# A change to a kernel

A Trainium2 kernel in raw Bass. Each change is traced through the code before it is run; then its result is given, and at the end why.

## The inputs

From the reference program:

~~~python
D_MODEL = 2048
BATCH = 1
SEQ = 512
DEPTH = 1
CHUNK = 64
SSM_WIDTH = D_MODEL // 2
SSM_GROUP = 16
N_SSM_GROUPS = SSM_WIDTH // SSM_GROUP
SSM_STATE = 64
DT_MIN = 1e-3
DT_MAX = 1e-1
HEAD_DIM = 64
N_HEADS = (D_MODEL // 2) // HEAD_DIM
N_KV_HEADS = max(1, N_HEADS // 8)
Q_PER_KV = N_HEADS // N_KV_HEADS
ATTN_WIDTH = N_HEADS * HEAD_DIM
KV_WIDTH = N_KV_HEADS * HEAD_DIM
WINDOW = 128
WINDOW_CHUNKS = WINDOW // CHUNK
KEY_BLOCK = WINDOW_CHUNKS * CHUNK
D_FF = -(-8 * D_MODEL // (3 * 256)) * 256
OFF_U = 0
OFF_Q = OFF_U + SSM_WIDTH
OFF_K = OFF_Q + ATTN_WIDTH
OFF_V = OFF_K + KV_WIDTH
OFF_GA = OFF_V + KV_WIDTH
OFF_GB = OFF_GA + D_MODEL
IN_WIDTH = OFF_GB + D_MODEL
RMS_EPS = 1e-6
NEG_INF = -1e30
kernel_name = 'hybrid_s5_swa_sink_chunk_encoder'
_drawn_inputs = setup_inputs
def setup_inputs(seed: int = 0) -> dict:
    key = jax.random.key(seed)
    ks = jax.random.split(key, 24)
    f32 = jnp.float32
    def nrm(k, shape, scale):
        return jax.random.normal(k, shape, f32) * scale
    nl, g, p, c = DEPTH, N_SSM_GROUPS, SSM_STATE, SSM_GROUP
    n_idx = jnp.arange(p, dtype=f32)
    return {
        'x': nrm(ks[0], (BATCH, SEQ, D_MODEL), 1.0),
        'norm1_g': 1.0 + nrm(ks[1], (nl, D_MODEL), 0.01),
        'w_in': nrm(ks[2], (nl, D_MODEL, IN_WIDTH), D_MODEL ** -0.5),
        'lam_re': -0.5 + nrm(ks[3], (nl, g, p), 0.01),
        'lam_im': math.pi * n_idx + nrm(ks[4], (nl, g, p), 0.01),
        'log_dt': jax.random.uniform(ks[5], (nl, g), f32, math.log(DT_MIN), math.log(DT_MAX)),
        'b_re': nrm(ks[6], (nl, g, p, c), c ** -0.5),
        'b_im': nrm(ks[7], (nl, g, p, c), c ** -0.5),
        'c_re': nrm(ks[8], (nl, g, c, p), p ** -0.5),
        'c_im': nrm(ks[9], (nl, g, c, p), p ** -0.5),
        'd_skip': nrm(ks[10], (nl, g, c), 1.0),
        'w_glu': nrm(ks[11], (nl, SSM_WIDTH, SSM_WIDTH), SSM_WIDTH ** -0.5),
        'b_glu': nrm(ks[12], (nl, SSM_WIDTH), 0.01),
        'sinks': nrm(ks[13], (nl, N_HEADS), 1.0),
        'w_a': nrm(ks[14], (nl, SSM_WIDTH, D_MODEL), SSM_WIDTH ** -0.5),
        'w_b': nrm(ks[15], (nl, ATTN_WIDTH, D_MODEL), ATTN_WIDTH ** -0.5),
        'w_o': nrm(ks[16], (nl, D_MODEL, D_MODEL), D_MODEL ** -0.5),
        'norm2_g': 1.0 + nrm(ks[17], (nl, D_MODEL), 0.01),
        'w_gate': nrm(ks[18], (nl, D_MODEL, D_FF), D_MODEL ** -0.5),
        'w_up': nrm(ks[19], (nl, D_MODEL, D_FF), D_MODEL ** -0.5),
        'w_down': nrm(ks[20], (nl, D_FF, D_MODEL), D_FF ** -0.5),
        'normf_g': 1.0 + nrm(ks[21], (D_MODEL,), 0.01),
    }
def setup_inputs(seed=0):
    import zlib
    import numpy as np
    out = dict(_drawn_inputs(seed))
    spreads = {}
    factors = {'norm1_g': 8.0,
     'lam_re': 64.0,
     'b_re': 2.934,
     'b_im': 2.974,
     'c_re': 2.954,
     'c_im': 2.958,
     'b_glu': 60.434,
     'sinks': 3.484,
     'norm2_g': 31.38,
     'normf_g': 30.548}
    for name, (base, spread) in spreads.items():
        noise = np.random.default_rng([zlib.crc32(name.encode()), seed]).standard_normal(out[name].shape)
        drawn = base * np.exp(spread * noise) if base else spread * noise
        out[name] = __import__('jax').numpy.asarray(drawn.astype(out[name].dtype))
    for name, factor in factors.items():
        out[name] = (out[name] * factor).astype(out[name].dtype)
    return out
~~~

## The kernel

This version passes the check below. Parts that the changes do not touch are left out, as marked.

~~~python
import math
from contextlib import ExitStack
import numpy as np
import concourse.bass as bass
from concourse import mybir
F32 = mybir.dt.float32
F32R = mybir.dt.float32r
ACT = mybir.ActivationFunctionType
ALU = mybir.AluOpType
AX = mybir.AxisListType
P = 128
D = 2048
T = 512
TT = T // P
KT = D // P
HALF = 1024
HT = HALF // P
IN_W = 6400
OFF_Q, OFF_K, OFF_V, OFF_GATE = 1024, 2048, 2176, 2304
DFF = 5632
UNIT = KT * P
NG, GC, NS = 64, 16, 64
L = 8
M = T // L
GP = NG // 2
GB = 8
SCAN = 7
NBLK = GP // GB
# ... lines 29 to 31 left out
KEYS = 128
FB, FT = 4, 11
DK = [4, 4, 3]
NB = D // 512
EPS = 1e-6
# ... lines 37 to 42 left out
U_GATE = 18
U_GLU = 50
U_AB = 54
U_O = 70
U_FF = 86
FB_UNITS = 2 * FT + NB * len(DK)
U_END = U_FF + FB * FB_UNITS
class Chain:
    def __init__(self, eng, sem):
        self.eng, self.sem, self.base, self.n, self.saved = eng, sem, 0, 0, []
    def count(self, ins):
        ins.then_inc(self.sem, 1)
# ... lines 55 to 64 left out
def build(nc, x, norm1_g, w_in, lam_re, lam_im, log_dt, b_re, b_im, c_re, c_im, d_skip, w_glu, b_glu,
# ... lines 66 to 68 left out
    with ctx:
# ... lines 70 to 80 left out
        act_hi = at("act_hi", [P, KT, T], 48, F32R)
        act_lo = at("act_lo", [P, KT, T], 80, F32R)
        ident = at("ident", [P, P], 112)
        vec_t = at("vec_t", [P, 48], 112.5)
        b_half = at("b_half", [P, HT], 112.6875)
        stat = at("stat", [P, 4, TT], 112.71875)
# ... lines 87 to 93 left out
        ssq_p = at("ssq_p", [P, 2, TT], 113)
        a8 = at("a8", [P, 2, 2, GP], 113.5)
        A = 114
        xt = at("xt", [P, TT, D], A)
        x1 = at("x1", [P, TT, D], A)
# ... lines 99 to 140 left out
        zz = at("zz", [P, HT, T], A + 64)
# ... lines 142 to 146 left out
        xn = at("xn", [P, TT, D], A + 32)
# ... lines 148 to 152 left out
        xg = at("xg", [P, TT, D], 48)
        bank = [ctx.enter_context(nc.psum_tensor(f"bank{i}", [P, 512], F32)) for i in range(8)]
# ... lines 155 to 159 left out
        x_here = [sem(f"x_here{t}") for t in range(TT)]
# ... lines 161 to 163 left out
        ssq_ready, var_ready = sem("ssq_ready"), sem("var_ready")
        root_ready, rstd_ready = sem("root_ready"), sem("rstd_ready")
        xa_ready = sem("xa_ready")
        xn_ready = sem("xn_ready")
        tr_done = sem("tr_done")
# ... lines 169 to 187 left out
        y_arg, y_tanh, zz_ready = sem("y_arg"), sem("y_tanh"), sem("zz_ready")
        zhi_ready, zlo_ready = sem("zhi_ready"), sem("zlo_ready")
# ... lines 190 to 194 left out
        xres_here, normf_here = sem("xres_here"), sem("normf_here")
        tok_done = sem("tok_done")
        tok_free = sem("tok_free")
# ... lines 198 to 200 left out
        by_g_ready = sem("by_g_ready")
        out_ready, out_st = sem("out_ready"), sem("out_st")
# ... lines 203 to 206 left out
        x_v = x[0].rearrange("(t p) n -> p t n", p=P)
# ... lines 208 to 210 left out
        def arrived(q, p):
            return 16 * q + 16
# ... lines 213 to 216 left out
        def _(sp):
# ... lines 218 to 221 left out
            for t in range(TT):
                sp.dma_start(xt[:, t, :], x_v[:, t, :]).then_inc(x_here[t], 16)
            def load(u, p, src, dst, first=False):
                if not first:
                    sp.wait_ge(lo_ready, u - 1)
                sp.dma_start(dst, src).then_inc(raw_here[p], 16)
            def load_in(b, first=False):
                cols = [b * P, b * P + NBLK * P, b * (2 * P) + OFF_Q, b * (2 * P) + (OFF_Q + P)]
# ... lines 230 to 261 left out
            with sp.Fori(0, 8) as j:
                for i in range(2):
                    cols = bass.ds(j * (2 * P) + i * P, P)
                    load(U_AB + 2 * j + i, i, wa_v[:, :, cols], slot(raw, i, P)[:, 0:HT])
                    sp.dma_start(slot(raw, i, P)[:, HT:KT], wb_v[:, :, cols]).then_inc(raw_here[i], 16)
# ... lines 267 to 281 left out
            sp.wait_ge(out_st, 16 * TT)
        @block.gpsimd
        def _(pool):
            own = Chain(pool, pool_own)
            pool.wait_ge(x_here[TT - 1], 16)
# ... lines 287 to 327 left out
            v.tensor_tensor(b_sb[:, 1], b_sb[:, 1], t0, ALU.add).then_inc(b_scaled, 1)
# ... lines 329 to 377 left out
            pool.wait_ge(zz_ready, HT)
# ... lines 379 to 383 left out
            with pool.Fori(1, 8) as j:
                for i in range(2):
                    pool.wait_ge(mrg_ready, 2 * j + i - 1)
                    apart(pool)
# ... lines 388 to 394 stand in the diff
            for n in range(NB):
                cols = slice(512 * n, 512 * n + 512)
                for t in range(TT):
                    pool.wait_ge(tok_free, 4 + NB * TT * FB + TT * n + t + 1)
                    pool.tensor_tensor(xg[:, t, cols], x1[:, t, cols], normf[:, cols], ALU.mult
                                       ).then_inc(by_g_ready, 1)
        @block.scalar
        def _(act):
            run = nc.scalar.activation
            def hi(q, p, here, n=UNIT):
                act.wait_ge(raw_here[p], here)
                act.wait_ge(units_done, 2 * q + (p + 1))
# ... lines 407 to 424 stand in the diff
                act.dma_start(vec_raw[r0:r0 + n, :], v.rearrange("(k p) -> k p", p=P)).then_inc(const_here, 16)
            act.dma_start(sink_raw[:, :], sinks[0].partition_broadcast(P)).then_inc(const_here, 16)
            act.wait_ge(dt_here, 48)
            run(dt_r[:, :], dt_r[:, :], ACT.Exp).then_inc(dt_exp, 1)
            act.wait_ge(mag_arg, 1)
            run(lam[:, 2], lam[:, 2], ACT.Exp).then_inc(mag_ready, 1)
            act.wait_ge(ang_ready, 1)
            run(lam[:, 5], lam[:, 4], ACT.Sin, scale=0.5)
# ... lines 433 to 449 stand in the diff
                    if first and i == 0:
                        for e in (2, 3, 0, 1):
                            act.wait_ge(par_t, 2 + (e + 2) % 4)
                            run((b_sb if e < 2 else c_sb)[:, e % 2].rearrange("p g c -> p c g"),
                                bank[2 + e][:, :].rearrange("p (c g) -> p c g", g=GP), ACT.Copy).then_inc(par_out, 1)
                    run(u_p[:, i].rearrange("p s m -> p m s"), bank[i][:, :].rearrange("p (m s) -> p m s", s=L),
                        ACT.Copy).then_inc(read_out, 1)
                step(2)
                run(q_t[:, 2 * b, :], bank[0][:, :], ACT.Copy).then_inc(read_out, 1)
                for e in range(4):
                    act.wait_ge(bint_done, 4 * b + (e + 1))
                    run(bin_t[:, e // 2, 4 * (e % 2):4 * (e % 2) + 4, :],
                        bank[2 + e][:, :].rearrange("p (g w) -> p g w", w=P), ACT.Copy).then_inc(bint_ready, 1)
# ... lines 463 to 467 left out
                for e in range(2):
                    run(k_row[:, 4 * e:4 * e + 4, 7 * GC:], bank[6 + e][0:GP, :].rearrange("p (g w) -> p g w", w=P),
                        ACT.Copy).then_inc(krow_ready, 1)
                step(3)
                run(q_t[:, 2 * b + 1, :], bank[1][:, :], ACT.Copy).then_inc(read_out, 1)
                act.wait_ge(x_done, b + 1)
                for r in range(2):
                    run(state[:, :, r, bass.ds(b * GB, GB)].rearrange("p m g -> p g m"),
                        bank[2 + r][:, :].rearrange("p (g m) -> p g m", m=M), ACT.Copy).then_inc(state_in, 1)
# ... lines 477 to 482 left out
            run(k_pad[0:64, 0, CH:], bank[0][0:64, :], ACT.Copy).then_inc(kv_ev, 1)
            run(k_pad[64:P, 1, CH:], bank[0][64:P, :], ACT.Copy).then_inc(read_out, 1)
# ... lines 485 to 489 left out
            hi(9, 0, arrived(9, 0))
            unit_done(8, 1)
            run(v_t[:, CH:], bank[1][:, :], ACT.Copy).then_inc(read_out, 1)
            def load_y(t):
                h, b = t // NBLK, t % NBLK
                if t == 0:
                    act.wait_ge(y_stored, 16 * L * NBLK)
                elif t >= 2:
                    act.wait_ge(zz_ready, t - 1)
# ... lines 499 to 504 stand in the diff
                    hi(q0 + (i + 1) // 2, (i + 1) % 2, arrived(q0 + (i + 1) // 2, 0))
                    if z is not None:
                        if z + i == 0:
                            load_y(0)
# ... lines 509 to 514 stand in the diff
                    act.wait_ge(read_out, 4 * n + (U_GATE + i + 3))
                    act.dma_start(gate_s[4 * n + i], gate_o[:, i % 2, :]).then_inc(gate_st[i % 2], 16)
                    if z is not None:
                        act.wait_ge(y_arg, z + i + 1)
                        run(g_v[:, i % 2, :], g_v[:, i % 2, :], ACT.Tanh, scale=GELU_C).then_inc(y_tanh, 1)
                gate(0)
                act.wait_ge(scores_done, n + 1)
                run(v_c[:, :], bank[6][:, 0:P], ACT.Copy).then_inc(vc_ready, 1)
                act.wait_ge(neg_ready, n + 1)
                for j in range(PAIRS):
                    run(prob[:, j, :], score[:, j, :], ACT.Exp, bias=neg_max[:, j:j + 1], accum_out=den[:, j:j + 1])
                run(sink_e[:, :], sink_e[:, :], ACT.Exp).then_inc(exps, 1)
# ... lines 527 to 542 left out
            def y_part(b, h):
                act.wait_ge(y_done, 2 * b + (h + 1))
                run(y_sb[:, h], bank[7][:, :].rearrange("p (g m) -> p g m", m=M), ACT.Copy).then_inc(y_ev, 1)
            gates(0, first=True)
            with act.Fori(1, CH_Y) as n:
                gates(n)
            with act.Fori(CH_Y, CH_Z) as n:
# ... lines 550 to 558 stand in the diff
                run(yb_hi[:, 4 * e:4 * e + 4, :], q_t[:, 4 * e:4 * e + 4, :], ACT.Copy).then_inc(ybhi_ready, 1)
            for i in range(2):
                act.wait_ge(gate_st[i], 16 * 16)
            for i in range(4):
                u = U_GLU + i
                if i > 0:
                    hi((u + 1) // 2, (u + 1) % 2, arrived((u + 1) // 2, 0) + (16 if u + 1 == U_AB else 0))
# ... lines 566 to 572 left out
                for e in range(2):
                    n = 2 * i + e
                    act.wait_ge(glu_m, n + 1)
                    run(ya_hi[:, n, :], g_v[:, e, :], ACT.Copy, scale=0.25).then_inc(yahi_ready, 1)
            def merge(j, last=False):
                q = U_AB // 2 + j
                for i in range(2):
                    if i == 0:
                        hi(q, 1, 32 * j + (arrived(U_AB // 2, 1) + 16))
                    elif last:
                        hi(q + 1, 0, arrived(q + 1, 0) + 128)
                    else:
                        hi(q + 1, 0, 32 * j + (arrived(U_AB // 2, 0) + 48))
                    act.wait_ge(mrg_ready, 2 * j + (i + 1))
                    run(act_hi[:, 2 * j + i, :], mrg[:, i, :], ACT.Copy, scale=0.5).then_inc(mhi_ready, 1)
            with act.Fori(0, 7) as j:
                merge(j)
# ... lines 590 to 615 stand in the diff
                            q = q0 + FT + 3 * n + (u + 1) // 2
# ... lines 617 to 644 stand in the diff
        def _(dve):
            v = nc.vector
            own = Chain(dve, dve_own)
            def lo(u, p, n=UNIT):
# ... lines 649 to 666 stand in the diff
                v.tensor_scalar(lam[:, 3, h], lam[:, 1, h], dt_r[:, h:h + 1], None, ALU.mult)
            for h in range(2):
                ins = v.tensor_scalar(lam[:, 2, h], lam[:, 0, h], dt_r[:, h:h + 1], None, ALU.mult)
            ins.then_inc(mag_arg, 1)
            dve.wait_ge(mag_arg, 1)
            own(v.tensor_scalar(lam[:, 4], lam[:, 3], 1.0 / (2.0 * math.pi), ROUND, ALU.mult, ALU.add))
            own(v.tensor_scalar(lam[:, 7], lam[:, 4], -ROUND, None, ALU.add))
            for part in TWO_PI:
                own(v.scalar_tensor_tensor(lam[:, 3], lam[:, 7], -part, lam[:, 3], ALU.mult, ALU.add))
# ... lines 676 to 682 left out
            own(v.tensor_scalar(lam[:, 3], lam[:, 8], -1.0, None, ALU.add))
            own(v.tensor_tensor(lam[:, 4], lam[:, 0], lam[:, 0], ALU.mult))
            own(v.tensor_tensor(lam[:, 5], lam[:, 1], lam[:, 1], ALU.mult))
            own(v.tensor_tensor(lam[:, 4], lam[:, 4], lam[:, 5], ALU.add))
            own(v.reciprocal(lam[:, 12], lam[:, 4]))
            for out_, (i0, i1), (i2, i3), op in ((10, (3, 0), (9, 1), ALU.add), (11, (9, 0), (3, 1), ALU.subtract)):
# ... lines 689 to 691 left out
                ins = v.tensor_tensor(lam[:, out_], lam[:, 7], lam[:, 12], ALU.mult)
                if out_ == 10:
                    own(ins)
# ... lines 695 to 707 stand in the diff
            dve.wait_ge(const_here, 80)
# ... lines 709 to 715 stand in the diff
                    return tile[:, r, bass.ds(b * GB, GB), :]
                def pw(r, l0, n):
                    return powers[:, l0:l0 + n, r, bass.ds(b * GB, GB)].rearrange("p l g -> p g l")
                def product(out_, a, ar, pr, n, l0):
# ... lines 720 to 726 stand in the diff
                else:
                    dve.wait_ge(k_done, b)
                    dve.wait_ge(tab_stored, 48 * b)
# ... lines 730 to 733 left out
                own(v.tensor_tensor(cout[:, 0], cout[:, 0], ct, ALU.subtract))
                own(product(ct, c_sb, 1, 0, L + 1, 0))
                own(product(cout[:, 1], c_sb, 0, 1, L + 1, 0))
                v.scalar_tensor_tensor(cout[:, 1].rearrange("p g l c -> p (g l c)"),
                                       cout[:, 1].rearrange("p g l c -> p (g l c)"), -1.0, tmp[:, :],
                                       ALU.mult, ALU.subtract).then_inc(tab_c, 1)
# ... lines 740 to 753 left out
                v.tensor_tensor(b_in[:, 1], b_in[:, 1], bt, ALU.add).then_inc(tab_b, 1)
# ... lines 755 to 770 left out
            def gelu_arg(t):
                i = t % 2
                dve.wait_ge(yin_here[i], 32 * (t // 2 + 1))
                own(v.scalar_tensor_tensor(y_in[:, i, :], u_in[:, i, :], vec_t[:, 32 + t:33 + t], y_in[:, i, :],
                                           ALU.mult, ALU.add))
                own(v.tensor_tensor(g_v[:, i, :], y_in[:, i, :], y_in[:, i, :], ALU.mult))
                own(v.tensor_scalar(g_v[:, i, :], g_v[:, i, :], 0.044715, 1.0, ALU.mult, ALU.add))
                v.tensor_tensor(g_v[:, i, :], g_v[:, i, :], y_in[:, i, :], ALU.mult).then_inc(y_arg, 1)
            def gelu(t):
                i = t % 2
                dve.wait_ge(y_tanh, t + 1)
                v.scalar_tensor_tensor(zz[:, t, :].rearrange("p (m t) -> p t m", t=L),
# ... lines 783 to 788 stand in the diff
                    lo(u0 + i + 1, (i + 1) % 2)
                    if z is not None:
                        if i > 0:
# ... lines 792 to 798 left out
                for e in range(2):
                    own(v.tensor_tensor(score[:, 4 * e:4 * e + 4, :],
                                        bank[2 + e][:, :].rearrange("p (j w) -> p j w", w=KEYS),
                                        bias[:, 4 * e:4 * e + 4, :], ALU.add))
                if first:
# ... lines 804 to 806 left out
                own(v.tensor_tensor(sink_e[:, :], sink[:, :], row_max[:, :], ALU.subtract))
# ... lines 808 to 810 left out
                own(v.tensor_tensor(den[:, :], den[:, :], sink_e[:, :], ALU.add))
                own(v.reciprocal(den[:, :], den[:, :]))
                v.tensor_tensor(prob[:, :, :], prob[:, :, :], den[:, :].unsqueeze(2).to_broadcast([P, PAIRS, KEYS]),
# ... lines 814 to 819 stand in the diff
                if z is not None:
                    gelu(z + 3)
            attend(0, True)
            with dve.Fori(1, CH_Z) as n:
                own.enter(n - 1, 7)
                attend(n)
# ... lines 826 to 835 stand in the diff
                part = slice(4 * e, 4 * e + 4)
                v.tensor_tensor(yb_lo[:, part, :], q_t[:, part, :], yb_hi[:, part, :].bitcast(F32), ALU.subtract
                                ).then_inc(yblo_ready, 1)
            for i in range(2):
                dve.wait_ge(gate_st[i], 16 * 16)
            for i in range(4):
                u = U_GLU + i
                if i > 0:
                    lo(u + 1, (u + 1) % 2)
                for e in range(2):
# ... lines 846 to 850 left out
                    v.scalar_tensor_tensor(g_v[:, e, :], g_v[:, e, :], 1.0, zz[:, n, :], ALU.add, ALU.mult
                                           ).then_inc(glu_m, 1)
                for e in range(2):
                    n = 2 * i + e
# ... lines 855 to 860 stand in the diff
                    u = 2 * j + (U_AB + i)
                    lo(u + 1, (i + 1) % 2)
                    dve.wait_ge(gin_here[i], 32 * j + 32)
                    dve.wait_ge(units_done, u + 3)
                    own(v.scalar_tensor_tensor(mrg[:, i, :], gate_in[:, i, 0, :], 1.0, bank[i][:, :],
                                               ALU.add, ALU.mult))
                    v.scalar_tensor_tensor(gate_in[:, i, 1, :], gate_in[:, i, 1, :], 1.0, bank[2 + i][:, :],
                                           ALU.add, ALU.mult).then_inc(read_out, 1)
                    dve.wait_ge(read_out, u + 3)
                    v.tensor_tensor(mrg[:, i, :], mrg[:, i, :], gate_in[:, i, 1, :], ALU.add).then_inc(mrg_ready, 1)
                    dve.wait_ge(mhi_ready, 2 * j + (i + 1))
                    v.scalar_tensor_tensor(act_lo[:, 2 * j + i, :], mrg[:, i, :], 0.5,
                                           act_hi[:, 2 * j + i, :].bitcast(F32), ALU.mult, ALU.subtract
                                           ).then_inc(mlo_ready, 1)
                own.leave(8, 2)
            def add_tile(t, n, w, done):
                if t < TT - 1:
                    dve.wait_ge(tok_done, 3 * done + (t + 1))
                else:
                    dve.wait_ge(units_done, w)
                cols = bass.ds(n * 512, 512)
                v.tensor_tensor(x1[:, t, cols], x1[:, t, cols], bank[4 + t][:, :], ALU.add).then_inc(tok_free, 1)
# ... lines 883 to 917 stand in the diff
                    lo(2 * j + u0 + 2, 0)
                    dve.wait_ge(units_done, 2 * j + u0 + 4)
                    dve.wait_ge(ff_read, t + 2)
                    v.tensor_tensor(ff_m[:, :], ff_m[:, :], bank[1][:, :], ALU.mult).then_inc(up_read, 1)
                    dve.wait_ge(up_read, t + 2)
                    dve.wait_ge(ffhi_ready, t + 1)
# ... lines 924 to 929 stand in the diff
                            x_ = 3 * i + e
                            if not (very_last and x_ == 5):
                                lo(6 * n + (x_ + 1) + u0 + 2 * FT, (x_ + 1) % 2, DK[2] * 512 if e == 1 else UNIT)
                        c = 2 * n + i
                        w, done = 6 * n + (3 * i + 3 + 2) + u0 + 2 * FT, f * NB + 2 * n + (i + NB)
# ... lines 935 to 941 stand in the diff
                    down(0)
                    down(1, True)
# ... lines 944 to 950 stand in the diff
        def _(pe):
            mm = nc.tensor.matmul
            def three(out_, a_hi, a_lo, b_hi, b_lo, first, last):
                mm(out_, a_hi, b_hi, start=first, stop=False)
                mm(out_, a_hi, b_lo, start=False, stop=False)
                return mm(out_, a_lo, b_hi, start=False, stop=last)
            def unit_here(u):
                pe.wait_ge(lo_ready, u + 1)
            def tile_unit(u, p, out_):
                unit_here(u)
                for k in range(KT):
                    ins = three(out_, slot(w_hi, p, P)[:, k], slot(w_lo, p, P)[:, k], act_hi[:, k], act_lo[:, k],
                                k == 0, k == KT - 1)
                ins.then_inc(units_done, 1)
# ... lines 965 to 988 stand in the diff
            for i in range(4):
                ins = nc.tensor.transpose(bank[0][:, i * GP:(i + 1) * GP],
                                          lam[:, 8 + i].rearrange("g h p -> g (h p)"), ident[0:GP, 0:GP])
            ins.then_inc(par_t, 1)
            pe.wait_ge(const_here, 80)
# ... lines 994 to 1000 stand in the diff
                for c in range(GC):
                    if i < 2:
                        src = par[:, i].rearrange("g h (p c) -> g (h p) c", c=GC)[:, :, c]
                    else:
                        src = par[:, i].rearrange("g a n -> g (a n)")[:, c * P:(c + 1) * P]
                    ins = nc.tensor.transpose(bank[2 + i][:, c * GP:(c + 1) * GP], src, ident[0:GP, 0:GP])
                ins.then_inc(par_t, 1)
            def mixer_inputs(b, first=False):
                for i in range(3):
                    if not (first and i == 0):
                        in_unit(4 * b + i, i % 2)
                pe.wait_ge(tab_b, b + 1)
                for e in range(4):
                    for g in range(4):
                        ins = nc.tensor.transpose(bank[2 + e][:, g * P:(g + 1) * P],
                                                  b_in[:, e // 2, 4 * (e % 2) + g].rearrange("p l c -> p (l c)"),
                                                  ident[:, :])
                    ins.then_inc(bint_done, 1)
                for g in range(GB):
                    for r in range(2):
                        ins = mm(bank[6 + g // 4][0:GP, (g % 4) * P:(g % 4 + 1) * P], bb_pad[:, r, g, :],
                                 cout[:, r, g, 0:L, :].rearrange("p l c -> p (l c)"), start=r == 0, stop=r == 1)
                ins.then_inc(k_done, 1)
# ... lines 1024 to 1026 left out
                for h in range(2):
                    for g in range(GB):
                        for r in range(2):
                            ins = mm(bank[2 + r][64 * h:64 * h + 64, g * M:(g + 1) * M],
                                     bin_t[:, r, g, 64 * h:64 * h + 64], u2[:, GB * h + g, :], start=True, stop=True)
                ins.then_inc(x_done, 1)
# ... lines 1033 to 1037 left out
            def gates(n, y=None):
                u0 = 4 * n + U_GATE
# ... lines 1040 to 1042 left out
                for j in range(PAIRS):
                    for e in range(2):
                        rows = slice(64 * e, 64 * e + 64)
                        ins = mm(bank[2 + j // 4][rows, (j % 4) * KEYS:(j % 4 + 1) * KEYS], q_c[rows, j, :],
                                 k_c[rows, j // 4, :], start=True, stop=True)
                ins.then_inc(scores_done, 1)
# ... lines 1049 to 1053 left out
                for j in range(PAIRS):
                    ins = nc.tensor.transpose(bank[4 + j // 4][:, (j % 4) * P:(j % 4 + 1) * P], prob[:, j, :],
                                              ident[:, :])
                    if j % 4 == 3:
                        ins.then_inc(pt_done, 1)
# ... lines 1059 to 1063 left out
                for kv in range(2):
                    for e in range(2):
                        ins = mm(bank[6][64 * e:64 * e + 64, 256 * kv:256 * kv + 256], v_c[:, 64 * kv:64 * kv + 64],
                                 prob_t[:, 4 * kv:4 * kv + 4, 64 * e:64 * e + 64], start=True, stop=True)
                ins.then_inc(pv_done, 1)
            def y_part(b, h):
# ... lines 1070 to 1075 left out
                for g in range(GB):
# ... lines 1077 to 1079 left out
                    ins = mm(o, cy[rows, 1, g, :], st_c[rows, 1, g, :], start=False, stop=True)
                ins.then_inc(y_done, 1)
# ... lines 1082 to 1087 left out
            for i in range(4):
# ... lines 1089 to 1091 left out
                for k in range(HT):
                    if i == 0:
                        pe.wait_ge(zlo_ready, k + 1)
                    for e in range(2):
                        cols = slice(e * P, (e + 1) * P)
                        ins = three(bank[2 * e + p][:, :], slot(w_hi, p, 256)[:, k, cols],
                                    slot(w_lo, p, 256)[:, k, cols], act_hi[:, k], act_lo[:, k], k == 0, k == HT - 1)
                ins.then_inc(units_done, 1)
            pe.wait_ge(yblo_ready, 2)
            with pe.Fori(0, 8) as j:
                for i in range(2):
# ... lines 1103 to 1105 left out
                    for e, (a_hi, a_lo) in ((1, (yb_hi, yb_lo)), (0, (ya_hi, ya_lo))):
                        if e == 0:
                            pe.wait_ge(yalo_ready, HT)
                        for k in range(HT):
                            ins = three(bank[2 * e + i][:, :], slot(w_hi, i, P)[:, HT * e + k],
                                        slot(w_lo, i, P)[:, HT * e + k], a_hi[:, k], a_lo[:, k], k == 0, k == HT - 1)
                    ins.then_inc(units_done, 1)
            def tok_unit(u, p, kt0, kn, s_hi, s_lo, first, last, w):
                unit_here(u)
                for t in range(TT):
                    if first:
                        pe.wait_ge(tok_free, w + (t + 1))
                    for k in range(kn):
                        toks = slice(t * P, (t + 1) * P)
                        ins = three(bank[4 + t][:, :], s_hi[:, kt0 + k, toks], s_lo[:, kt0 + k, toks],
                                    slot(w_hi, p, 512)[:, k], slot(w_lo, p, 512)[:, k],
                                    first and k == 0, last and k == kn - 1)
                    if t == TT - 1:
                        ins.then_inc(units_done, 1)
                    elif last:
                        ins.then_inc(tok_done, 1)
            with pe.Fori(0, NB) as n:
# ... lines 1128 to 1134 stand in the diff
                if not first:
                    pe.wait_ge(ff_read, f * FT + j + 1)
                    tile_unit(2 * j + u0, 0, bank[0][:, :])
                pe.wait_ge(up_read, f * FT + j + 1)
                tile_unit(2 * j + u0 + 1, 1, bank[1][:, :])
            def ff_down(f):
                u0 = f * FB_UNITS + U_FF
                with pe.Fori(0, 2) as n:
                    for i in range(2):
                        for e in range(3):
                            x_ = 3 * i + e
                            pe.wait_ge(fflo_ready, f * FT + min(4 * e + 4, FT))
# ... lines 1147 to 1163 left out
    return np.ascontiguousarray(b.transpose(1, 2, 0, 3).reshape(P, PAIRS, KEYS), dtype=np.float32)
# ... lines 1165 to 1179 left out
~~~

## The check

Each version is built for the chip and then run in the instruction-level simulator with its race detector on. The run must end, and the outputs must be finite and agree with the reference within bounds. A version can fail by a data race, a semaphore race, a deadlock, NaN or inf, wrong values, a read of memory that it has not written, or a refusal by the build. The simulator fills memory that was never written with NaN and refuses most reads of bytes that still belong to an earlier tile.

## Change 1, to the kernel above

~~~diff
--- before.py
+++ after.py
@@ -388,7 +388,8 @@
                     for e in range(2):
                         pool.dma_start(gate_in[:, i, e, :], gate_s[2 * j + (16 * e + i)]).then_inc(gin_here[i], 16)
             pool.wait_ge(units_done, 2 + U_O)
-            pool.dma_start(x1[:, :, :], x_v).then_inc(xres_here, 16)
+            for t in range(TT):
+                pool.dma_start(x1[:, t, :], x_v[:, t, :]).then_inc(xres_here, 16)
             pool.wait_ge(mlo_ready, KT)
             pool.dma_start(normf[:, :], normf_g.partition_broadcast(P)).then_inc(normf_here, 16)
             pool.wait_ge(normf_here, 16)
@@ -407,18 +408,26 @@
                 run(w_hi[:, p, 0:n], raw[:, p, 0:n], ACT.Copy).then_inc(hi_ready, 1)
             def unit_done(q, p):
                 act.wait_ge(units_done, 2 * q + (p + 3))
-            def square(src, t):
-                run(act_lo[:, 4 * t:4 * t + 4, :].rearrange("p k n -> p (k n)"), src[:, t, :], ACT.Square,
-                    accum_out=stat[:, 0, t:t + 1]).then_inc(ssq_ready, 1)
-            def transposed(c, g0):
+            def square(src, t, cols, scratch, sums):
+                run(scratch, src[:, t, cols], ACT.Square, accum_out=sums[:, t:t + 1]).then_inc(ssq_ready, 1)
+            def early_squares(c, src, scratch):
+                for t in range(TT):
+                    act.wait_ge(tok_free, 4 + NB * TT * (FB if c == 2 else 0) + TT * (NB - 2) + t + 1)
+                    square(src, t, slice(0, D - 512), scratch[:, t, 0:D - 512], ssq_p[:, 0])
+            def norm_tile(c, t, dst, done):
+                act.wait_ge(var_ready, TT * c + t + 1)
+                run(stat[:, 2, t:t + 1], stat[:, 1, t:t + 1], ACT.Sqrt).then_inc(root_ready, 1)
+                act.wait_ge(rstd_ready, TT * c + t + 1)
+                src = x1 if c == 1 else dst
+                run(dst[:, t, HALF:], src[:, t, HALF:], ACT.Copy, scale=stat[:, 3, t:t + 1]).then_inc(done, 1)
+            def transposed(c, g0, q, here):
                 for k in range(KT):
                     act.wait_ge(tr_done, c * KT + k + 1)
                     run(act_hi[:, k, :], bank[1 + k % 7][:, :], ACT.Copy, scale=vec_t[:, g0 + k:g0 + k + 1]
                         ).then_inc(nhi_ready, 1)
-            def roots(c):
-                act.wait_ge(var_ready, c + 1)
-                run(stat[:, 2, :], stat[:, 1, :], ACT.Sqrt).then_inc(root_ready, 1)
-                act.wait_ge(rstd_ready, c + 1)
+                    if k == KT // 2:
+                        hi(q, 1, here)
+            scratch = act_lo[:, :, :].rearrange("p (t k) n -> p t (k n)", t=TT)
             act.dma_start(ident[:, :], ident_c[:, :]).then_inc(ident_here, 16)
             for r0, v, n in ((0, norm1_g[0], KT), (16, norm2_g[0], KT),
                              (32, d_skip[0].rearrange("g c -> (g c)"), HT), (40, b_glu[0], HT)):
@@ -433,17 +442,16 @@
             run(lam[:, 6], lam[:, 4], ACT.Sin).then_inc(sin_ready, 1)
             for t in range(TT):
                 act.wait_ge(x_here[t], 16)
-                square(xt, t)
-            roots(0)
-            for t in (2, 3):
-                run(xt[:, t, HALF:], xt[:, t, HALF:], ACT.Copy, scale=stat[:, 3, t:t + 1]).then_inc(xn_ready, 1)
+                square(xt, t, slice(0, D), scratch[:, t], stat[:, 0])
+                norm_tile(0, t, xt, xn_ready)
             hi(0, 0, arrived(0, 0))
             act.wait_ge(vec_ready, 1)
             run(b_half[:, :], vec_t[:, 40:48], ACT.Copy, scale=0.5).then_inc(read_out, 2)
-            transposed(0, 0)
+            transposed(0, 0, 0, arrived(0, 1))
             def mixer_inputs(b, first):
                 def step(i):
-                    hi(2 * b + (i + 1) // 2, (i + 1) % 2, arrived(2 * b + (i + 1) // 2, 0))
+                    if not (first and i == 0):
+                        hi(2 * b + (i + 1) // 2, (i + 1) % 2, arrived(2 * b + (i + 1) // 2, 0))
                     unit_done(2 * b + i // 2, i % 2)
                 for i in range(2):
                     step(i)
@@ -499,6 +507,10 @@
                 for dst, src in ((y_in, y_s), (u_in, u_s)):
                     act.dma_start(dst[:, t % 2, :], src[b, h * P:(h + 1) * P].rearrange("c t m -> c (t m)")
                                   ).then_inc(yin_here[t % 2], 16)
+            def z_hi(tiles):
+                for n in tiles:
+                    act.wait_ge(zz_ready, n + 1)
+                    run(act_hi[:, n, :], zz[:, n, :], ACT.Copy, scale=0.5).then_inc(zhi_ready, 1)
             def gates(n, first=False, y=None, z=None):
                 q0 = 2 * n + U_GATE // 2
                 def gate(i):
@@ -509,6 +521,8 @@
                         if z + i + 1 < HT:
                             load_y(z + i + 1)
                     unit_done(q0 + i // 2, i % 2)
+                    if z == HT - 4 and i == 3:
+                        z_hi((0, 1))
                     if not (first and i < 2):
                         act.wait_ge(gate_st[i % 2], 32 * n + 16 * (i // 2))
                     run(gate_o[:, i % 2, :], bank[i % 2][:, :], ACT.Tanh, scale=0.5).then_inc(read_out, 1)
@@ -550,9 +564,7 @@
                 gates(n, y=n - CH_Y)
             for n in range(CH_Z, NCH):
                 gates(n, z=4 * (n - CH_Z))
-            for n in range(HT):
-                act.wait_ge(zz_ready, n + 1)
-                run(act_hi[:, n, :], zz[:, n, :], ACT.Copy, scale=0.5).then_inc(zhi_ready, 1)
+            z_hi(range(2, HT))
             hi(U_GLU // 2, 1, arrived(U_GLU // 2, 1))
             act.wait_ge(yb_ready, NCH)
             for e in range(2):
@@ -590,26 +602,34 @@
             merge(7, last=True)
             def here(q):
                 return 16 * q + (16 + 128)
-            with act.Fori(0, NB) as n:
+            def out_block(n, last=False):
                 for i in range(4):
                     q = 2 * n + (U_O + i + 1) // 2
                     hi(q, (i + 1) % 2, here(q))
+                    if last and i == 2:
+                        early_squares(1, x1, xn)
+            with act.Fori(0, NB - 1) as n:
+                out_block(n)
+            out_block(NB - 1, last=True)
             for t in range(TT):
                 act.wait_ge(tok_free, 4 + (NB - 1) * TT + t + 1)
-                square(x1, t)
-            roots(1)
-            for t in (2, 3):
-                run(xn[:, t, :], x1[:, t, :], ACT.Copy, scale=stat[:, 3, t:t + 1]).then_inc(xn_ready, 1)
-            transposed(1, KT)
-            def ff_block(f, last=False):
+                square(x1, t, slice(D - 512, D), xn[:, t, D - 512:], ssq_p[:, 1])
+                norm_tile(1, t, xn, xn_ready)
+            transposed(1, KT, U_FF // 2, here(U_FF // 2))
+            def ff_block(f, first=False, last=False):
                 q0 = f * (FB_UNITS // 2) + U_FF // 2
-                with act.Fori(0, FT) as j:
-                    hi(q0 + j, 1, here(q0 + j))
+                def tiles(j, first=False):
+                    if not first:
+                        hi(q0 + j, 1, here(q0 + j))
                     unit_done(q0 + j, 0)
                     run(ff_t[:, :], bank[0][:, :], ACT.Tanh, scale=0.5).then_inc(ff_tanh, 1)
                     hi(q0 + j + 1, 0, here(q0 + j + 1))
                     act.wait_ge(up_read, f * FT + j + 2)
                     run(m_hi[:, j, :], ff_m[:, :], ACT.Copy, scale=0.5).then_inc(ffhi_ready, 1)
+                if first:
+                    tiles(0, first=True)
+                with act.Fori(1 if first else 0, FT) as j:
+                    tiles(j)
                 def down(n, very_last=False):
                     for u in range(6):
                         if not (very_last and u == 5):
@@ -617,28 +637,21 @@
                             full = u % 3 != 1
                             hi(q, (u + 1) % 2, here(q), UNIT if full else DK[2] * 512)
                         if very_last and u == 2:
-                            for t in range(TT):
-                                act.wait_ge(tok_free, 4 + NB * TT * (FB + 1) - 2 * TT + t + 1)
-                                run(act_lo[:, 4 * t + 4 - 3:4 * t + 4, :].rearrange("p k n -> p (k n)"),
-                                    x1[:, t, 0:D - 512], ACT.Square, accum_out=ssq_p[:, 0, t:t + 1]
-                                    ).then_inc(ssq_ready, 1)
+                            early_squares(2, x1, scratch)
                 if last:
                     down(0)
                     down(1, True)
                 else:
                     with act.Fori(0, 2) as n:
                         down(n)
-            with act.Fori(0, FB - 1) as f:
+            ff_block(0, first=True)
+            with act.Fori(1, FB - 1) as f:
                 ff_block(f)
             ff_block(FB - 1, last=True)
             for t in range(TT):
                 act.wait_ge(tok_free, 4 + NB * TT * (FB + 1) - TT + t + 1)
-                run(act_lo[:, t, :], x1[:, t, D - 512:], ACT.Square, accum_out=ssq_p[:, 1, t:t + 1]
-                    ).then_inc(ssq_ready, 1)
-                act.wait_ge(var_ready, 2 + t + 1)
-                run(stat[:, 2, t:t + 1], stat[:, 1, t:t + 1], ACT.Sqrt).then_inc(root_ready, 1)
-                act.wait_ge(rstd_ready, 2 + t + 1)
-                run(xg[:, t, HALF:], xg[:, t, HALF:], ACT.Copy, scale=stat[:, 3, t:t + 1]).then_inc(out_ready, 1)
+                square(x1, t, slice(D - 512, D), scratch[:, t, D - 512:], ssq_p[:, 1])
+                norm_tile(2, t, xg, out_ready)
                 act.wait_ge(out_ready, 2 * t + 2)
                 act.dma_start(out_v[:, t, :], xg[:, t, :]).then_inc(out_st, 16)
         @block.vector
@@ -649,18 +662,30 @@
                 dve.wait_ge(hi_ready, u + 1)
                 v.tensor_tensor(w_lo[:, p, 0:n], raw[:, p, 0:n], w_hi[:, p, 0:n].bitcast(F32), ALU.subtract
                                 ).then_inc(lo_ready, 1)
-            def transposed(c, g0):
+            def transposed(c, g0, u):
                 for k in range(KT):
                     dve.wait_ge(nhi_ready, c * KT + k + 1)
                     v.scalar_tensor_tensor(act_lo[:, k, :], bank[1 + k % 7][:, :], vec_t[:, g0 + k:g0 + k + 1],
                                            act_hi[:, k, :].bitcast(F32), ALU.mult, ALU.subtract
                                            ).then_inc(nlo_ready, 1)
-            def rstd(c):
-                dve.wait_ge(ssq_ready, TT * (c + 1))
-                v.tensor_scalar(stat[:, 1, :], stat[:, 0, :], 1.0 / D, EPS, ALU.mult, ALU.add).then_inc(var_ready, 1)
-                dve.wait_ge(root_ready, c + 1)
-                v.reciprocal(stat[:, 3, :], stat[:, 2, :]).then_inc(rstd_ready, 1)
-                dve.wait_ge(rstd_ready, c + 1)
+                    if k == KT // 2:
+                        lo(u, 1)
+            def norm_tile(c, t, dst, done):
+                if c == 0:
+                    dve.wait_ge(ssq_ready, t + 1)
+                else:
+                    dve.wait_ge(ssq_ready, TT * 2 * c + t + 1)
+                    own(v.tensor_tensor(stat[:, 0, t:t + 1], ssq_p[:, 0, t:t + 1], ssq_p[:, 1, t:t + 1], ALU.add))
+                v.tensor_scalar(stat[:, 1, t:t + 1], stat[:, 0, t:t + 1], 1.0 / D, EPS, ALU.mult, ALU.add
+                                ).then_inc(var_ready, 1)
+                dve.wait_ge(root_ready, TT * c + t + 1)
+                if c == 2:
+                    dve.wait_ge(by_g_ready, NB * TT - TT + t + 1)
+                v.reciprocal(stat[:, 3, t:t + 1], stat[:, 2, t:t + 1]).then_inc(rstd_ready, 1)
+                dve.wait_ge(rstd_ready, TT * c + t + 1)
+                src = x1 if c == 1 else dst
+                v.tensor_scalar(dst[:, t, 0:HALF], src[:, t, 0:HALF], stat[:, 3, t:t + 1], None, ALU.mult
+                                ).then_inc(done, 1)
             dve.wait_ge(dt_here, 48)
             dve.wait_ge(dt_exp, 1)
             for h in range(2):
@@ -695,13 +720,8 @@
             ins.then_inc(af_ready, 1)
             dve.wait_ge(par_t, 1)
             v.tensor_copy(ab_f[:, :, :], bank[0][:, 0:4 * GP].rearrange("p (k g) -> p k g", g=GP)).then_inc(par_out, 1)
-            rstd(0)
             for t in range(TT):
-                v.tensor_scalar(xt[:, t, 0:HALF], xt[:, t, 0:HALF], stat[:, 3, t:t + 1], None, ALU.mult
-                                ).then_inc(xa_ready, 1)
-            for t in (0, 1):
-                v.tensor_scalar(xt[:, t, HALF:], xt[:, t, HALF:], stat[:, 3, t:t + 1], None, ALU.mult
-                                ).then_inc(xn_ready, 1)
+                norm_tile(0, t, xt, xa_ready)
             lo(0, 0)
             dve.wait_ge(units_done, 2)
             v.tensor_copy(vec_t[:, :], bank[7][:, 0:48]).then_inc(vec_ready, 1)
@@ -709,7 +729,7 @@
             for e in range(2):
                 v.tensor_copy(sink[64 * e:64 * e + 64, :], sink_raw[64 * e:64 * e + 64, e::2])
             dve.wait_ge(vec_ready, 1)
-            transposed(0, 0)
+            transposed(0, 0, 1)
             own(v.memset(bb_pad[:, :, :, :], 0.0))
             def tables(b, first):
                 def blk(tile, r):
@@ -720,7 +740,8 @@
                     shape = [P, GB, n, GC]
                     return v.tensor_tensor(out_, blk(a, ar).unsqueeze(2).to_broadcast(shape),
                                            pw(pr, l0, n).unsqueeze(3).to_broadcast(shape), ALU.mult)
-                lo(4 * b + 1, 1)
+                if not first:
+                    lo(4 * b + 1, 1)
                 if first:
                     dve.wait_ge(par_out, 5)
                     dve.wait_ge(powers_ready, 1)
@@ -783,6 +804,11 @@
                                        g_v[:, i, :].rearrange("p (t m) -> p t m", t=L), 1.0,
                                        y_in[:, i, :].rearrange("p (t m) -> p t m", t=L), ALU.add, ALU.mult
                                        ).then_inc(zz_ready, 1)
+            def z_lo(tiles):
+                for n in tiles:
+                    dve.wait_ge(zhi_ready, n + 1)
+                    v.scalar_tensor_tensor(act_lo[:, n, :], zz[:, n, :], 0.5, act_hi[:, n, :].bitcast(F32),
+                                           ALU.mult, ALU.subtract).then_inc(zlo_ready, 1)
             def attend(n, first=False, z=None):
                 u0 = 4 * n + U_GATE
                 def lo_gelu(i):
@@ -814,6 +840,8 @@
                                 ALU.mult).then_inc(prob_ready, 1)
                 lo_gelu(2)
                 lo_gelu(3)
+                if z == HT - 4:
+                    z_lo((0, 1))
                 dve.wait_ge(pv_done, n + 1)
                 v.tensor_scalar(q_t[:, :, bass.ds(n * CH, CH)], bank[6][:, :].rearrange("p (j w) -> p j w", w=CH),
                                 1.0, None, ALU.mult).then_inc(yb_ready, 1)
@@ -826,10 +854,7 @@
                 own.leave(CH_Z - 1, 7)
             for n in range(CH_Z, NCH):
                 attend(n, z=4 * (n - CH_Z))
-            for n in range(HT):
-                dve.wait_ge(zhi_ready, n + 1)
-                v.scalar_tensor_tensor(act_lo[:, n, :], zz[:, n, :], 0.5, act_hi[:, n, :].bitcast(F32),
-                                       ALU.mult, ALU.subtract).then_inc(zlo_ready, 1)
+            z_lo(range(2, HT))
             lo(U_GLU + 1, 1)
             for e in range(2):
                 dve.wait_ge(ybhi_ready, e + 1)
@@ -855,6 +880,7 @@
                     dve.wait_ge(yahi_ready, n + 1)
                     v.scalar_tensor_tensor(ya_lo[:, n, :], g_v[:, e, :], 0.25, ya_hi[:, n, :].bitcast(F32),
                                            ALU.mult, ALU.subtract).then_inc(yalo_ready, 1)
+            v.memset(stat[:, 2, :], 0.0).then_inc(tok_free, TT)
             with dve.Fori(0, 8) as j:
                 own.enter(j, 2)
                 for i in range(2):
@@ -883,35 +909,27 @@
             def add_up(n, w, done):
                 for t in range(TT):
                     add_tile(t, n, w, done)
-            def last_norm(t):
-                dve.wait_ge(ssq_ready, 2 * TT + TT + t + 1)
-                own(v.tensor_tensor(stat[:, 0, t:t + 1], ssq_p[:, 0, t:t + 1], ssq_p[:, 1, t:t + 1], ALU.add))
-                v.tensor_scalar(stat[:, 1, t:t + 1], stat[:, 0, t:t + 1], 1.0 / D, EPS, ALU.mult, ALU.add
-                                ).then_inc(var_ready, 1)
-                dve.wait_ge(root_ready, 2 + t + 1)
-                dve.wait_ge(by_g_ready, NB * TT - TT + t + 1)
-                v.reciprocal(stat[:, 3, t:t + 1], stat[:, 2, t:t + 1]).then_inc(rstd_ready, 1)
-                dve.wait_ge(rstd_ready, 2 + t + 1)
-                v.tensor_scalar(xg[:, t, 0:HALF], xg[:, t, 0:HALF], stat[:, 3, t:t + 1], None, ALU.mult
-                                ).then_inc(out_ready, 1)
-            v.memset(stat[:, 2, :], 0.0).then_inc(tok_free, 4)
-            dve.wait_ge(xres_here, 16)
-            with dve.Fori(0, NB) as n:
+            dve.wait_ge(xres_here, 16 * TT)
+            def out_split(n):
                 for i in range(4):
                     lo(4 * n + (U_O + i + 1), (i + 1) % 2)
+            with dve.Fori(0, NB - 1) as n:
+                out_split(n)
                 add_up(n, 4 * n + (U_O + 4 + 2), n)
-            dve.wait_ge(tok_free, 4 + NB * TT)
-            rstd(1)
-            for t in (0, 1):
-                v.tensor_scalar(xn[:, t, :], x1[:, t, :], stat[:, 3, t:t + 1], None, ALU.mult).then_inc(xn_ready, 1)
-            transposed(1, KT)
+            n = NB - 1
+            out_split(n)
+            for t in range(TT):
+                add_tile(t, n, 4 * n + U_O + 4 + 2, n)
+                norm_tile(1, t, xn, xa_ready)
+            transposed(1, KT, U_FF + 1)
             v.memset(stat[:, 0, :], 0.0).then_inc(ff_read, 1)
             v.memset(stat[:, 1, :], 0.0).then_inc(up_read, 1)
-            def ff_block(f, last=False):
+            def ff_block(f, first=False, last=False):
                 u0 = f * FB_UNITS + U_FF
-                with dve.Fori(0, FT) as j:
+                def tiles(j, first=False):
                     t = f * FT + j
-                    lo(2 * j + u0 + 1, 1)
+                    if not first:
+                        lo(2 * j + u0 + 1, 1)
                     dve.wait_ge(ff_tanh, t + 1)
                     v.scalar_tensor_tensor(ff_m[:, :], ff_t[:, :], 1.0, bank[0][:, :], ALU.add, ALU.mult
                                            ).then_inc(ff_read, 1)
@@ -924,6 +942,10 @@
                     v.scalar_tensor_tensor(m_lo[:, j, :], ff_m[:, :], 0.5, m_hi[:, j, :].bitcast(F32),
                                            ALU.mult, ALU.subtract).then_inc(fflo_ready, 1)
                     dve.wait_ge(fflo_ready, t + 1)
+                if first:
+                    tiles(0, first=True)
+                with dve.Fori(1 if first else 0, FT) as j:
+                    tiles(j)
                 def down(n, very_last=False):
                     for i in range(2):
                         for e in range(3):
@@ -935,7 +957,7 @@
                         if very_last and i == 1:
                             for t in range(TT):
                                 add_tile(t, c, w, done)
-                                last_norm(t)
+                                norm_tile(2, t, xg, out_ready)
                         else:
                             add_up(c, w, done)
                 if last:
@@ -944,7 +966,8 @@
                 else:
                     with dve.Fori(0, 2) as n:
                         down(n)
-            with dve.Fori(0, FB - 1) as f:
+            ff_block(0, first=True)
+            with dve.Fori(1, FB - 1) as f:
                 ff_block(f)
             ff_block(FB - 1, last=True)
         @block.tensor
@@ -965,24 +988,28 @@
             def in_unit(u, p):
                 pe.wait_ge(read_out, u + 1)
                 tile_unit(u, p, bank[p][:, :])
-            def transposes(src, c, k):
+            def transpose(src, t, k):
+                return nc.tensor.transpose(bank[1 + k % 7][:, t * P:(t + 1) * P], src[:, t, k * P:(k + 1) * P],
+                                           ident[:, :])
+            def norm_and_unit(src, c, u):
                 for t in range(TT):
-                    ins = nc.tensor.transpose(bank[1 + k % 7][:, t * P:(t + 1) * P], src[:, t, k * P:(k + 1) * P],
-                                              ident[:, :])
-                ins.then_inc(tr_done, 1)
-            def norm_and_unit(src, c, u):
-                for k in range(7):
-                    transposes(src, c, k)
+                    pe.wait_ge(xa_ready, TT * c + t + 1)
+                    for k in range(7):
+                        ins = transpose(src, t, k)
+                        if t == TT - 1:
+                            ins.then_inc(tr_done, 1)
                 for k in range(KT):
                     pe.wait_ge(nlo_ready, c * KT + k + 1)
                     if k == 0:
                         unit_here(u)
                     ins = three(bank[0][:, :], slot(w_hi, 0, P)[:, k], slot(w_lo, 0, P)[:, k], act_hi[:, k],
                                 act_lo[:, k], k == 0, k == KT - 1)
-                    if k == 1 and c == 0:
-                        pe.wait_ge(xn_ready, TT)
+                    if k == 1:
+                        pe.wait_ge(xn_ready, TT * (c + 1))
                     if 1 <= k <= KT - 7:
-                        transposes(src, c, k + 6)
+                        for t in range(TT):
+                            tr = transpose(src, t, k + 6)
+                        tr.then_inc(tr_done, 1)
                 ins.then_inc(units_done, 1)
             pe.wait_ge(ident_here, 16)
             pe.wait_ge(af_ready, 1)
@@ -994,7 +1021,6 @@
             nc.tensor.transpose(bank[7][:, 0:48], vec_raw[:, :], ident[0:48, 0:48]).then_inc(units_done, 2)
             pe.wait_ge(vec_ready, 1)
             pe.wait_ge(par_out, 1)
-            pe.wait_ge(xa_ready, TT)
             norm_and_unit(xt, 0, 0)
             pe.wait_ge(par_here, 96)
             for i in (2, 3, 0, 1):
@@ -1128,7 +1154,6 @@
                 for i in range(4):
                     pe.wait_ge(mlo_ready, 4 * i + 4)
                     tok_unit(4 * n + (U_O + i), i % 2, 4 * i, 4, act_hi, act_lo, i == 0, i == 3, 4 * n)
-            pe.wait_ge(xn_ready, 2 * TT)
             norm_and_unit(xn, 1, U_FF)
             def ff_tiles(f, j, first=False):
                 u0 = f * FB_UNITS + U_FF
~~~

### Trace

1. Hunks in order.
- Pool: the `x1` load becomes four DMAs, each adding 16 to `xres_here`.
- ACT: `square`, `early_squares` and `norm_tile` replace `roots`. They touch `stat`, `ssq_p`, `xt`, `x1`, `xg`, the scratch view of `act_lo`, and `xn`. `transposed` gains one `hi` at k = 8.
- ACT start: square and norm run per tile; `hi(0,1)` moves out of step 0.
- ACT gates: `z_hi((0,1))` runs in the last chunk, the rest later.
- ACT output projection: the last block is peeled and squares of columns 0:1536 are written into `xn`. The first `ff` tile and block are peeled.
- DVE: `norm_tile`, `lo` inside `transposed`, `z_lo`, the `tok_free` memset moved before the merges, `add_tile` interleaved with `norm_tile(1, t, ...)`.
- PE: the first seven transposes go token tile by token tile behind `xa_ready`; `xn_ready` is waited at k = 1 for both norms; `wait_ge(xn_ready, 2 * TT)` and `wait_ge(xa_ready, TT)` are removed.

2. Residual load. The four DMAs add 64 in all, and DVE waits `xres_here, 16 * TT` = 64. Only the full total meets that, so shared use of one semaphore does not matter. `tok_free` adds start after it, so ACT reads of `x1` are behind it too.

3. Norm 0, counts. ACT's square t raises `ssq_ready` to t+1; DVE waits t+1, adds to `var_ready`; ACT waits `var_ready` t+1, Sqrt, `root_ready`; DVE waits t+1, reciprocal, `rstd_ready`; both halves are scaled. For t = 0: 1, 1, 1, 1. For t = 3: 4 each. Can ACT block DVE before DVE arrives? `sin_ready` and the exponentials are issued by ACT before its loop, and the `par_t` that DVE waits for comes from PE before any norm wait. No cycle appears.

4. Norm 0, data. Square t reads all of `xt[:, t]`; DVE's in-place write of 0:1024 follows `ssq_ready` and `root_ready`. PE's k = 0..6 reads columns 0:896, all in the DVE half. k = 7 ends at 1024, and k = 8 onward is ACT's half, read after `wait_ge(xn_ready, TT * (c + 1))` = 4. The banks 1..7 are free: `vec_ready` covers bank 7, and bank 0 is not a transpose target. That closes for c = 0.

5. Moved `hi`/`lo`. For c = 0, `hi(0, 1, ...)` waits `units_done` 2, already given by the `vec_raw` transpose. For c = 1, q = 43, p = 1 needs 88, which is 2 plus units 0..85, all finished output units. The last `out_block` has already done unit 86 (q = 6 + 74/2 = 43, p = 0). The peeled `tiles(0, first=True)` skips exactly unit 87 on ACT and on DVE, so `hi_ready` and `lo_ready` stay in sequence.

6. `z_hi((0,1))`. In chunk n = 7, z = 4, i = 3, `unit_done(24, 1)` waits `units_done` 52, i.e. units 0..49 are done. Gate unit 49 is the last reader of `act_hi`/`act_lo` in this phase, so overwriting tiles 0 and 1 is ordered. `zz_ready` 1 and 2 came from the previous chunk. DVE's `z_lo` waits `zhi_ready`, hence inherits that order.

7. Memset of `stat[:, 2, :]` moved ahead. It gives `tok_free` = 4 earlier. The first `tok_unit` still waits `mlo_ready, 4`, and the attention users of banks 4..7 precede the `yb` and GLU work. ACT's next write to `stat[:, 2]` is after a `tok_free` wait. Ordered.

8. `early_squares(1, x1, xn)`: thresholds are 4 + 4*2 + t + 1 = 13..16, the adds of n = 2, so columns 0:1536 are final. DVE performs the n = 2 adds without needing ACT's i = 3 of the last block, so no deadlock. `ssq_ready` totals: 4 + 4 early = 8, then 9..12; DVE waits `TT * 2 * c + t + 1` = 9..12. For c = 2: 17..20, matching. Other occupants of A+32..A+64 are in omitted lines; nothing is concluded from them.

9. Norm 1 on DVE and PE, by hand. The output projection accumulates token tile t in `bank[4 + t]`, and DVE's add reads it: `v.tensor_tensor(x1[:, t, cols], x1[:, t, cols], bank[4 + t][:, :], ALU.add)`. The last block is now:
`add_tile(0)` reads bank 4; `norm_tile(1, 0)` raises `xa_ready` from 4 to 5; then `add_tile(1)` reads bank 5; `norm_tile(1, 1)` gives 6; `add_tile(2)` reads bank 6; and so on to bank 7.
PE, done with unit 85, enters `norm_and_unit(xn, 1, U_FF)`. For t = 0 it waits `xa_ready, TT * c + t + 1` = 5 and runs k = 0..6 into `bank[1 + k % 7][:, 0:128]`, which are banks 1, 2, 3, 4, 5, 6, 7.

10. Does anything hold the k = 4 transpose (bank 5) until `add_tile(1)` has read bank 5? `xa_ready` = 5 is signalled by an instruction that precedes `add_tile(1)` on DVE. There is no `tok_free` wait in `norm_and_unit`; `unit_here` and `nlo_ready` come only after the four-tile loop, and the former `wait_ge(xn_ready, 2 * TT)`, which came after all `tok_free` increments because DVE waited `tok_free, 4 + NB * TT`, has been removed. Could the sum be read early elsewhere? No: `add_tile(1)` is the only read of bank 5 for this block, on an in-order engine.
So PE's writes to banks 5, 6 and 7, columns 0:128, are unordered with DVE's reads of those banks. The Trainium skill's PSUM page says TensorE writing and VectorE reading one bank and quadrant at once raises a collision and is not arbitrated. Bank 7's partial sum waits through two more norm rounds with ACT, so its first 128 columns would very probably be overwritten before `add_tile(3)`.

11. Norm 0 had no such pending data, and norm 2 has no PE transposes. Its scratch is `act_lo`, whose readers, the up/gate units, ended before the `tok_free` values waited for. `xg` lies over `act_hi`, not over the scratch.

12. Weighing. Counts of semaphores agree everywhere traced, so no hang is forecast. The fault in step 10 needs no special schedule: no edge exists from `add_tile(1..3)` to the transposes of tile 0. The race detector should meet it at the second norm, ahead of any comparison that would show wrong values. Forecast: a data race on PSUM banks 5 to 7.

Verdict before the run: it fails with a data race (chance of passing: 4 in 100).

### Result

The version failed with a data race.

~~~text
PsumBankConflict: PSUM bank conflict (core 0): PE WRITE(bank5) and the earlier DVE READ(bank5) both use PSUM bank 5, partitions 0-31, and nothing orders them: the earlier instruction is DVE instruction #467 and engine PE is only synchronized with DVE instructions through #466.
Prior Instruction I-3140 : DVE TensorTensor wait:S[tok_done]>=11 out=[dt.float32@x1_68_set+3584:[[8192, 128], [1, 512]]] in=[dt.float32@x1_68_set+3584:[[8192, 128], [1, 512]], dt.float32@bank5_set:[[512, 128], [1, 512]]] op=AluOpType.add  update:S[tok_free]++1
Current Instruction I-5934 :  PE Matmult out=[dt.float32@bank5_set:[[512, 128], [1, 128]]] in=[dt.float32@ident_54_set:[[128, 128], [1, 128]], dt.float32@xn_117_set+512:[[8192, 128], [1, 128]]] start_tensor_calc=True stop_tensor_calc=True is_transpose=True tile_size=(128, 128) tile_position=(0, 0) 
~~~

## Trying a fix

Step 10 found this fault. The message's DVE read of bank5 is its `add_tile(1)`; the PE transpose is k = 4 of tile 0. PE knows DVE through #466, the add is #467. Banks 6 and 7 need the same edge, so the wait belongs before each transpose.

~~~diff
--- before.py
+++ after.py
@@ -996,4 +996,6 @@
                     pe.wait_ge(xa_ready, TT * c + t + 1)
                     for k in range(7):
+                        if c == 1 and t == 0 and k > 3:
+                            pe.wait_ge(tok_free, 4 + (NB - 1) * TT + k - 2)
                         ins = transpose(src, t, k)
                         if t == TT - 1:
~~~

At k = 4, 5 and 6 PE waits for `tok_free` 18, 19 and 20, the counts raised by the last adds from banks 5, 6 and 7. Bank 4 is already behind `xa_ready` 5. Those adds need only unit 85 and ACT's norms, neither of which needs these transposes, so no cycle arises. Per-tile norms and early squares stay. The remaining risk is an overlap of `xn` scratch with a left-out tensor. Chance of passing: 85 in 100.

The patched version passed the check.

The pass confirms, for this race, that the waits order each first write to banks 5, 6 and 7 after the add that reads it; no chip run was made. The patch cures the fault: each wait asks only for the add from the bank that its transpose writes. It still holds back some writes that were safe, such as those of tiles 1 and 2 into banks 1 to 4: PE runs in order and waits for 20 at k = 6, so tiles 1 and 2 are transposed only after every add. The change otherwise stays, its hunks untested singly.

## Why change 1 failed

A wait orders only what is ordered before the signal that meets it: `xa_ready` at 5 vouches for columns 0:1024 of tile 0 of `xn` and for the add from bank 4, not for sums still held in other banks. Before the change, `pe.wait_ge(xn_ready, 2 * TT)` protected these transposes, since DVE raised its share only after `dve.wait_ge(tok_free, 4 + NB * TT)`. By the Trainium skill's PSUM page the two accesses collide without arbitration if they meet in time, and a transpose that comes early overwrites unread sums, so a chip could report an error or give wrong values.

The trace in hindsight. The forecast of a data race was right, and steps 9 and 10 decided it. Step 5 calls units 0..85 output units, but by `U_O` and `U_FF` only units 70..85 are; its count of 88 does not depend on that. Step 8 left the other occupants of `xn`'s space open, and step 7's claim that the attention users of banks 4..7 come first rests partly on lines left out. The patched version passes with both parts unchanged, which settles them for the simulator only. The overwrite of bank 7 foreseen in step 10 was not run to its values.

To carry over. When a per-tile signal replaces a wait for a whole phase, list every PSUM bank or other buffer that the consumer writes after its first wait, and check that this signal, or another wait, puts each write after the last earlier use by another engine of those bytes or that bank, not only after the write of the tile's own data.
